# A change to a kernel

A Trainium2 kernel in raw Bass. Each change is traced through the code before it is run; then its result is given, and at the end why.

## The inputs

From the reference program:

~~~python
D_MODEL = 1024
BATCH = 1
SEQ = 256
DEPTH = 1
DEC_BATCH = 1
DEC_SEQ = 64
PAST_LEN = 128
CHUNK = 64
QBLOCK = 128
GLA_HEADS = 4
GLA_DK = D_MODEL // 8
GLA_DV = D_MODEL // 4
GLA_LOW_RANK = 16
GLA_TAU = 16.0
SB_HEADS = 16
SB_DH = D_MODEL // SB_HEADS
N_GROUPS = 4
EXPERTS_PER_GROUP = 8
N_EXPERTS = N_GROUPS * EXPERTS_PER_GROUP
TOP_K_IN_GROUP = 2
EXPERT_FF = D_MODEL // 2
DEEPNORM_ALPHA = (2.0 * DEPTH) ** 0.25
DEEPNORM_BETA = (8.0 * DEPTH) ** -0.25
LN_EPS = 1e-5
GLA_QK = GLA_HEADS * GLA_DK
GLA_V = GLA_HEADS * GLA_DV
SB_W = SB_HEADS * SB_DH
IN_SPLITS = (GLA_QK, GLA_QK, GLA_V, GLA_V, GLA_LOW_RANK, SB_W, SB_W, SB_W, D_MODEL, D_MODEL)
IN_WIDTH = sum(IN_SPLITS)
IN_OFFSETS = tuple(int(o) for o in np.cumsum(IN_SPLITS)[:-1])
kernel_name = "streaming_gla_stickbreak_hmoe"
~~~

The reference program's inputs, by name, type and shape:

~~~text
x_prompt: float32 [1, 256, 1024]
x_sample: float32 [1, 64, 1024]
cache_sb_k: float32 [1, 1, 128, 16, 64]
cache_sb_v: float32 [1, 1, 128, 16, 64]
state_gla: float32 [1, 1, 4, 128, 256]
c_prompt: float32 [1, 1024]
c_sample: float32 [1, 1024]
w_cond: float32 [1, 1024, 6144]
b_cond: float32 [1, 6144]
w_in: float32 [1, 1024, 8208]
w_gla_a2: float32 [1, 16, 512]
b_gla_a: float32 [1, 512]
gla_norm_g: float32 [1, 4, 256]
w_branch_a: float32 [1, 1024, 1024]
w_branch_b: float32 [1, 1024, 1024]
w_out: float32 [1, 1024, 1024]
ln1_g: float32 [1, 1024]
ln1_b: float32 [1, 1024]
w_group: float32 [1, 1024, 4]
b_group: float32 [1, 4]
w_router: float32 [1, 1024, 32]
b_router: float32 [1, 32]
w_exp_gate: float32 [1, 32, 1024, 512]
w_exp_up: float32 [1, 32, 1024, 512]
w_exp_down: float32 [1, 32, 512, 1024]
ln2_g: float32 [1, 1024]
ln2_b: float32 [1, 1024]
~~~

## The kernel

This version passes the check below. Parts that the changes do not touch are left out, as marked.

~~~python
from contextlib import ExitStack
import concourse.bass as bass
from concourse import mybir
F32 = mybir.dt.float32
F32R = mybir.dt.float32r
BF16 = mybir.dt.bfloat16
I32 = mybir.dt.int32
ALU = mybir.AluOpType
ACT = mybir.ActivationFunctionType
AXX = mybir.AxisListType.X
P = 128
D = 1024
KT = D // P
SEQ, DSEQ, PAST = 256, 64, 128
T = SEQ + DSEQ
TR = (128, 128, 64)
TC = (slice(0, 128), slice(128, 256), slice(256, 320))
GH, DK, DV = 4, 128, 256
# ... lines 19 to 21 left out
E = NG * EPG
FF = 512
FT = FF // P
EPS = 1e-5
ALPHA = 2.0 ** 0.25
# ... lines 27 to 33 left out
CB = 512
CW = KT * CB
DENSE_RING = 2
HI_SLOT, COND_SLOT = 2, 3
# ... lines 38 to 45 stand in the diff
    groups, chunks, turns = [], [], []
    def chunk(matrix, col, slot=None):
        if slot is None:
            slot = sum(c[2] < DENSE_RING for c in chunks) % DENSE_RING
        chunks.append((matrix, col, slot))
    def cond(c, slot=None):
# ... lines 52 to 58 left out
    def project(name, i, matrix, first, engine="act"):
# ... lines 60 to 70 left out
    for name, first, n in (("qa", 0, 4), ("ka", 512, 4), ("va", 1024, 8)):
# ... lines 72 to 74 left out
    for name, first in (("qb", 3088), ("kb", 4112), ("vb", 5136)):
# ... lines 76 to 79 left out
    for name, first in (("ga", 2048), ("gta", 6160), ("gtb", 7184)):
        for i in range(KT):
            project(name, i, "in", first)
            if n % 3 == 1:
# ... lines 84 to 97 stand in the diff
    return sum(g[2] == engine for g in GROUPS[:upto + 1])
def build(nc, a, out):
    ctx = ExitStack()
    with ctx:
        def sb(name, shape, dt=F32, stack=ctx):
            return stack.enter_context(nc.sbuf_tensor(name, shape, dt))
        def sem(name):
            return ctx.enter_context(nc.semaphore(name))
        ident = sb("ident", [P, P])
        ones = sb("ones", [P, P])
# ... lines 108 to 124 left out
        mod = sb("mod", [P, 6 * KT, 2])
        total = sb("total", [P, GH])
        eps_col = sb("eps_col", [P, 1])
        stats = sb("stats", [P, 12, 12])
        mv = sb("mv", [P, 12, 2])
# ... lines 130 to 134 left out
        w_lo = [sb(f"w_lo{i}", [P, KT, CB], F32R, s0_) for i in range(DENSE_RING)]
        w_hi = sb("w_hi", [P, KT, CB], F32R, s0_)
        s0_.close()
        ring = [sb(f"ring{i}", [P, CW]) for i in range(DENSE_RING + 1)]
# ... lines 139 to 148 left out
        s0 = sb("s0", [P, GH, DV], F32, s1)
        s1_ = ExitStack()
        w_lra_hi = sb("w_lra_hi", [P, KT, RANK], F32R, s1_)
# ... lines 152 to 157 stand in the diff
        h_lo1 = sb("h_lo1", [P, KT, T], F32R, s1_)
        s1_.close()
        obT = sb("obT", [P, KT, T], F32, s1)
# ... lines 161 to 166 left out
        s1_ = ExitStack()
# ... lines 168 to 171 left out
        s1_ = ExitStack()
# ... lines 173 to 190 left out
        m_hi = sb("m_hi", [P, KT, T], F32R, s2_)
        m_lo = sb("m_lo", [P, KT, T], F32R, s2_)
# ... lines 193 to 202 left out
        ones_r = sb("ones_r", [P, P], F32R, s2_)
        s2_.close()
        oa_lo = sb("oa_lo", [P, KT, T], F32R, s2)
# ... lines 206 to 214 stand in the diff
        hf = sb("hf", [P, 3, D])
        x2n = hf
        gf_rows = sb("gf_rows", [P, 2, D])
# ... lines 218 to 239 left out
        s4 = ExitStack()
        ln1 = sb("ln1", [P, 2, D], F32, s4)
        s4.close()
        xrow = [sb(f"xrow{i}", [P, CB]) for i in range(3)]
        xg = hf[:, 1, 0:CB].rearrange("p (q c s) -> p q c s", q=4, c=2)
        gs = hf[:, 0, 0:FF]
# ... lines 246 to 251 stand in the diff
        ybuf = nc.dram_tensor("expert_rows", [4 * T, CB], F32, kind="Internal").ap()
        hbuf = nc.dram_tensor("expert_inputs", [2 * T, CB], F32, kind="Internal").ap()
        bank = [ctx.enter_context(nc.psum_tensor(f"bank{i}", [P, 512], F32)) for i in range(8)]
        names = """const_ready rows_in x_in lra_in misc_in vecs_in x1_in cols_t silu_ready mod_ready xn_ready xn_t xt_ready
            h_dve h_act h_pool hi_ready lo_ready lra_hi lra_lo h_moved ob_hi_ready ob_lo_ready cond_in
# ... lines 257 to 263 stand in the diff
            scattered1 scattered2 index_ps weighted summed_pool gated_pool comb_in0 comb_in1 comb_in2 vcol_ready
            pcol_ready fin_ready stored act_chain dve_chain pool_chain gla_stored rstd_ready nrm_sum pe_passed
            pool_passed""".split()
        S = {n: sem(n) for n in names}
# ... lines 268 to 271 left out
            def add(self, ins):
                self.n += 1
                return ins.then_inc(self.s, 1)
            def done(self):
                self.eng.wait_ge(self.s, self.n)
        def consumed(i):
            return S["proj_ready"], max(n for n, g in enumerate(GROUPS) if g[3] == i) + 1
        USED = ("gu_ps", "gu_ps", "down_ps")
        def arrived(i):
            slot = DENSE[i][2]
            return (S["cond_in"] if slot == COND_SLOT else chunk_in[slot]), 16 * sum(c[2] == slot for c in DENSE[:i + 1])
# ... lines 283 to 293 stand in the diff
            def expert_chunk(e, q, slot):
                s = chunk_in[slot]
                dst = ring[slot]
                if q < 2:
                    w = (a["w_exp_gate"], a["w_exp_up"])[q][0]
                    src = w[bass.ds(e, 1)].rearrange("e (p k) n -> p (e k n)", k=KT)
                    sp.dma_start(dst[:, :], src).then_inc(s, 16)
                else:
                    src = a["w_exp_down"][0][bass.ds(e, 1)].rearrange("e (p f) n -> p (e f n)", f=FT)
                    sp.dma_start(dst[:, :], src).then_inc(s, 16)
            sp.dma_start(rows[0:8, :], a["c_prompt"].rearrange("a (k p) -> (a k) p", p=P)).then_inc(S["rows_in"], 16)
            sp.dma_start(rows[8:16, :], a["c_sample"].rearrange("a (k p) -> (a k) p", p=P)).then_inc(S["rows_in"], 16)
            sp.dma_start(rows[16:64, :], a["b_cond"].rearrange("a (k p) -> (a k) p", p=P)).then_inc(S["rows_in"], 16)
# ... lines 307 to 312 stand in the diff
            for i in sorted(range(ND), key=freed):
                name, c0, slot = DENSE[i]
                before = [n for n in range(i) if DENSE[n][2] == slot]
                if before:
                    sp.wait_ge(*consumed(before[-1]))
# ... lines 318 to 341 stand in the diff
                        sp.wait_ge(S[USED[q]], it * 3 + (r + 1))
                        expert_chunk(it * 3 + (3 + r), q, base(r) + q)
            for e in (30, 31):
                for q in range(3):
                    sp.wait_ge(S[USED[q]], e - 2)
                    expert_chunk(e, q, base(e) + q)
            sp.wait_ge(S["plan_ready"], 1)
            n_over = sp.value_load(plan_i[0:1, 2 * OVER:2 * OVER + 1], min_val=0, max_val=OVER)
            with sp.If(n_over > 0):
                with sp.Fori(0, n_over) as i:
                    e = sp.value_load(plan_i[0:1, bass.ds(i, 1)], min_val=0, max_val=E - 1)
                    for q in range(3):
                        sp.wait_ge(S[USED[q]], i + E)
# ... lines 355 to 359 left out
        def _(pool):
# ... lines 361 to 413 left out
            for j in range(ROUNDS):
                ch.done()
                lo, hi = E * j, E * j + E
# ... lines 417 to 423 left out
            def rest(upto):
                while rests[0] < min(upto, len(PROJECTIONS)):
                    n = rests[0]
                    slot, c = DENSE[GROUPS[PROJECTIONS[n]][3]][2], slice((n % 4) * P, (n % 4 + 1) * P)
                    raw = ring[slot][:, :].rearrange("p (k n) -> p k n", k=KT)
                    pool.wait_ge(S["hi_ready"], n + 1)
                    pool.tensor_tensor(w_lo[slot][:, :, c], raw[:, :, c], w_hi[:, :, c].bitcast(F32), ALU.subtract)\
                        .then_inc(S["lo_ready"], 1)
                    rests[0] += 1
# ... lines 433 to 455 left out
            pool.dma_start(x1[:, 0:2, :], a["x_prompt"][0].rearrange("(t p) d -> p t d", p=P)).then_inc(S["x1_in"], 16)
            pool.dma_start(x1[0:64, 2, :], a["x_sample"][0]).then_inc(S["x1_in"], 16)
            rest(PROJECTIONS.index(group_index("ba", 0)) + 3)
            pool.dma_start(w_route[:, :, 0:NG], a["w_group"][0].rearrange("(k p) n -> p k n", p=P)).then_inc(S["x1_in"], 16)
            pool.dma_start(w_route[:, :, NG:NG + E], a["w_router"][0].rearrange("(k p) n -> p k n", p=P)).then_inc(S["x1_in"], 16)
# ... lines 461 to 470 stand in the diff
                    pool.wait_ge(S["xg_t"], n - 2)
                if not isinstance(n, int):
                    pool.sem_inc(S["pool_passed"], 1)
# ... lines 474 to 483 left out
            pool.wait_ge(S["norm_ready"], 3)
# ... lines 485 to 492 left out
            with pool.Fori(0, (E - 3) // 6) as it:
                for r in range(1, 7):
                    gather(it * 6 + (r + 2), (r + 2) % 6, (r + 2) % 3, True)
                    scatter(it * 6 + r, r % 6, r % 3)
# ... lines 497 to 502 stand in the diff
            pool.dma_start(ln2[:, 1, :], a["ln2_b"][0].partition_broadcast(P)).then_inc(S["vecs_in"], 16)
            scatter(E - 1, (E - 1) % 6, (E - 1) % 3)
            pool.wait_ge(S["plan_ready"], 1)
            n_over = pool.value_load(plan_i[0:1, 2 * OVER:2 * OVER + 1], min_val=0, max_val=OVER)
            with pool.If(n_over > 0):
                with pool.Fori(0, n_over) as i:
# ... lines 509 to 526 left out
            pool.tensor_tensor(y1, y1, gf_rows[:, 0, :], ALU.mult).then_inc(S["gated_pool"], 1)
        @block.scalar
        def _(act):
# ... lines 530 to 540 left out
            def take(name, i):
                n = g[0]
                assert GROUPS[n][:2] == (name, i)
                src = bank[n % PROJ_BANKS]
                act.wait_ge(S["proj_ready"], n + 1)
# ... lines 546 to 562 left out
                elif name in ("vat", "vbt"):
                    dst = va if name == "vat" else vb
                    X.activation(dst[:, 0:2, i * P:i * P + P], src[:, 0:2 * P].rearrange("p (t d) -> p t d", t=2), ACT.Copy)
                    ins = X.activation(dst[0:64, 2, i * P:i * P + P], src[0:64, 2 * P:3 * P], ACT.Copy)
                else:
                    dst = {"ga": ga, "gta": gta, "gtb": gtb}[name]
# ... lines 569 to 579 left out
            act.wait_ge(S["nrm_sum"], 1)
# ... lines 581 to 587 left out
            X.activation(w_lra_hi[:, :, :], w_lra[:, :, :], ACT.Copy).then_inc(S["lra_hi"], 1)
            def modulate(k):
                for g_, c in ((0, slice(0, SEQ)), (1, slice(SEQ, T))):
                    ch.add(X.activation(htmp[k][:, c], htmp[k][:, c], ACT.Identity, bias=mod[:, k, g_:g_ + 1],
                                        scale=mod[:, KT + k, g_:g_ + 1]))
# ... lines 593 to 603 left out
            def high(n):
                if n >= len(PROJECTIONS):
                    return
                i = GROUPS[PROJECTIONS[n]][3]
                c = slice((n % 4) * P, (n % 4 + 1) * P)
                act.wait_ge(*arrived(i))
                if n >= 4:
                    act.wait_ge(S["proj_ready"], PROJECTIONS[n - 4] + 1)
                raw = ring[DENSE[i][2]][:, :].rearrange("p (k n) -> p k n", k=KT)
                X.activation(w_hi[:, :, c], raw[:, :, c], ACT.Copy).then_inc(S["hi_ready"], 1)
# ... lines 614 to 618 left out
            def log_gate(t):
# ... lines 620 to 625 left out
                X.activation(la[0:n, t, :], la[0:n, t, :], ACT.Ln, bias=1.0).then_inc(S["exp_ready"], 1)
# ... lines 627 to 653 left out
            act.wait_ge(S["taken_act"], taken_count(group_index("vbt", 7), "act"))
# ... lines 655 to 664 left out
            act.wait_ge(S["nrm_sum"], 2)
            deviation(0, 12)
            def soft(h):
# ... lines 668 to 675 left out
                X.activation(b[:, :], b[:, :], ACT.Ln, bias=1.0).then_inc(S["l_ready"], 1)
# ... lines 677 to 695 left out
            first = PROJECTIONS.index(g[0])
            act.wait_ge(S["proj_ready"], g[0])
            for j in range(KT):
                act.wait_ge(S["o_taken"], j + 1)
                X.activation(ob_hi[:, j, :], obT[:, j, :], ACT.Copy).then_inc(S["ob_hi_ready"], 1)
            high(first + 3)
            act.wait_ge(S["taken_act"], g[0])
            X.activation(gtb[:, :, :], gtb[:, :, :], ACT.Sigmoid).then_inc(S["sig_ready"], 1)
            X.activation(ga[:, :, :], ga[:, :, :], ACT.Silu).then_inc(S["sig_ready"], 1)
            high(first + 4)
            X.activation(gta[:, :, :], gta[:, :, :], ACT.Sigmoid).then_inc(S["sig_ready"], 1)
            for j in range(KT):
                if j >= 2:
                    high(first + 3 + j)
                act.wait_ge(S["oa_ready"], j + 1)
                X.activation(oa_hi[:, j, :], ga[:, j, :], ACT.Copy).then_inc(S["oa_hi_ready"], 1)
# ... lines 712 to 753 stand in the diff
            act.wait_ge(S["ex_in"], 2)
            X.activation(r1[:, 5, :], r1[:, 4, :], ACT.Exp).then_inc(S["ex_out"], 1)
            def silu(n):
                act.wait_ge(S["gu_ps"], n + 1)
                X.activation(gs[SLOTS:P, :], bank[1][0:SLOTS, :], ACT.Silu).then_inc(S["gs_ready"], 1)
            def rows_out(n, b, before):
                act.wait_ge(S["down_ps"], n + 1)
                if before is not None:
                    act.wait_ge(S[f"scattered{b}"], before * 16)
                X.activation(ystage[b][:, :], bank[3][:, :], ACT.Copy).then_inc(S["ys_ready"], 1)
            def step(n, b, before):
                silu(n)
                rows_out(n, b, before)
# ... lines 767 to 777 stand in the diff
            n_over = act.value_load(plan_i[0:1, 2 * OVER:2 * OVER + 1], min_val=0, max_val=OVER)
            with act.If(n_over > 0):
                with act.Fori(0, n_over) as i:
# ... lines 781 to 785 left out
            for t in range(3):
                m = TR[t]
                act.wait_ge(S[f"comb_in{t}"], 16)
                for k in range(2 if t == 1 else 1):
                    y = comb[t][0:m, k * D:k * D + D]
                    X.activation(y, y, ACT.Copy, scale=wts[0:m, k, t:t + 1]).then_inc(S["weighted"], 1)
            for i, t in enumerate(LAST_ORDER):
                act.wait_ge(S["nrm_sum"], 9 + i)
                deviation(t, 1)
            for i, t in enumerate(LAST_ORDER):
                act.wait_ge(S["fin_ready"], i + 1)
                dst = out["y_prompt"][0][t * P:t * P + P, :] if t < 2 else out["y_sample"][0]
                act.dma_start(dst, x1[0:TR[t], t, :]).then_inc(S["stored"], 16)
            act.wait_ge(S["stored"], 16 * 5)
        @block.tensor
        def _(pe):
            mm = nc.tensor.matmul
            cur = [0]
            def chunk():
                while DENSE[cur[0]][0] != "cond":
                    cur[0] += 1
                i = cur[0]
                pe.wait_ge(*arrived(i))
                cur[0] += 1
                return (cond_slot if DENSE[i][2] == COND_SLOT else ring[DENSE[i][2]])[:, :].rearrange("p (k n) -> p k n", k=KT)
            pe.wait_ge(S["const_ready"], 1)
            pe.wait_ge(S["rows_in"], 64)
            nc.tensor.transpose(bank[7][:, 0:72], rows[0:72, :], ident[0:72, 0:72]).then_inc(S["cols_t"], 1)
            g = [0]
            def free_bank():
                n = g[0]
                if n >= PROJ_BANKS:
                    who = GROUPS[n - PROJ_BANKS][2]
                    pe.wait_ge(S["taken_act" if who == "act" else "taken_dve"], taken_count(n - PROJ_BANKS, who))
                return bank[n % PROJ_BANKS]
            def close(ins):
                g[0] += 1
                ins.then_inc(S["proj_ready"], 1)
# ... lines 824 to 831 left out
            def cond_turn():
                n = max(i for i in range(g[0]) if GROUPS[i][0] == "cr")
                pe.wait_ge(S["taken_act"], taken_count(n, "act"))
# ... lines 835 to 840 left out
            def value_turn(name, i):
                pe.wait_ge(S["taken_act"], taken_count(group_index(name[:2], i), "act"))
# ... lines 843 to 871 left out
            def feat(x_hi, x_lo):
                n = PROJECTIONS.index(g[0])
                b = free_bank()
                pe.wait_ge(S["lo_ready"], n + 1)
                close(three(b[:, 0:T], slice((n % 4) * P, (n % 4 + 1) * P), w_hi, w_lo[DENSE[GROUPS[g[0]][3]][2]], x_hi, x_lo))
# ... lines 877 to 996 left out
            def rest(h):
                z, s = bank[4 + h % 4], (sp_hi[h % 2], sp_lo[h % 2])
                pe.wait_ge(S["sp_ready"], h + 1)
                for part in s:
                    mm(z[:, :], tri_r[:, :], part[:, :], start=False, stop=False, skip_group_check=True)
                for i, part in enumerate(s):
                    mm(z[:, 128:256], ones_r[:, :], part[:, 256:384], start=False, stop=False, skip_group_check=True)
                    last = mm(z[:, 384:448], ones_r[:, :], part[:, 448:512], start=False, stop=(i == 1), skip_group_check=True)
                last.then_inc(S["rest_ready"], 1)
# ... lines 1006 to 1050 left out
            for i in range(KT):
# ... lines 1052 to 1055 left out
                if i % 2:
                    pe.wait_ge(S["gfr_in"], i // 2 + 1)
                    if i == 1:
                        pe.wait_ge(S["kb_tok"], 6)
                    else:
                        pe.wait_ge(S["gf_ready"], i // 2)
                    mm(bank[5][:, :], ones[:, :], diag[:, :], start=True, stop=True).then_inc(S["gfr_ps"], 1)
                if i == 0:
                    pe.wait_ge(S["on_ready"], 1)
                if i >= 2:
                    pe.wait_ge(S["oa_ready"], i - 1)
                else:
                    pe.wait_ge(S["o_taken"], KT)
                for t in range(3):
                    n = TR[t]
                    last = nc.tensor.transpose(bank[3 + i % 2][:, TC[t]], on[0:n, t, i * P:i * P + P], ident[0:n, 0:n])
                last.then_inc(S["on_t"], 1)
            pe.wait_ge(S["gf_ready"], 4)
            pe.wait_ge(S["oa_lo_ready"], KT)
# ... lines 1075 to 1094 stand in the diff
                    last = nc.tensor.transpose(b[0:TR[t], j * P:j * P + P], h2T[:, 4 * c + j, TC[t]], ident[:, :])
                last.then_inc(S["hb_t"], 1)
            def turn_norm(t):
                m = TR[t]
                pe.wait_ge(S["norm_ready"], t + 1)
                if t == 2:
                    pe.wait_ge(S["h2_act"], 2)
                for c in range(2):
                    for j in range(4):
                        k = 4 * c + j
                        last = nc.tensor.transpose(bank[NORM_BANKS[t][c]][:, j * P:j * P + m],
                                                   x2n[0:m, t, k * P:k * P + P], ident[0:m, 0:m])
                    last.then_inc(S["norm_t"], 1)
            def logits(t):
                for k in range(KT):
                    last = mm(bank[0][0:NG + E, TC[t]], w_route[:, k, :], h2T[:, k, TC[t]], start=(k == 0),
                              stop=(k == KT - 1), skip_group_check=True)
# ... lines 1112 to 1135 stand in the diff
                for u in range(t):
                    mm(r, ones_b[:, :], chosen[:, u, :], start=(u == 0), stop=False)
                mm(r, tri_b[:, :], chosen[:, t, :], start=(t == 0), stop=True)
            for t in range(3):
# ... lines 1140 to 1144 left out
            def index(n):
                pe.wait_ge(S["onehot_ready"], n + 1)
                if not isinstance(n, int) or n:
                    pe.wait_ge(S["sidx_ready"], n)
                for t in range(3):
                    m = TR[t]
                    last = mm(bank[5][:, 0:2], onehot[0:m, t, :], vcol[0:m, t, :], start=(t == 0), stop=(t == 2))
                last.then_inc(S["index_ps"], 1)
# ... lines 1153 to 1197 left out
            index(0)
            index(1)
            pe.wait_ge(S["pick_ready"], 1)
            mm(bank[4][:, 64:64 + OVER], q_rep[:, :], pick[:, :], start=True, stop=True)
            mm(bank[4][0:1, 96:96 + OVER], q_iota[:, 0:1], pick[:, :], start=True, stop=True)
# ... lines 1203 to 1214 stand in the diff
            turn_hidden(E - 1)
            down(E - 1, base(E - 1), last_use)
            n_over = pe.value_load(plan_i[0:1, 2 * OVER:2 * OVER + 1], min_val=0, max_val=OVER)
            with pe.If(n_over > 0):
                with pe.Fori(0, n_over) as i:
# ... lines 1220 to 1229 left out
        def _(dve):
            V = nc.vector
            ch = Chain(dve, S["dve_chain"])
            def tile_stats(i0, src, n):
                for c in range(2):
                    ch.add(V.bn_stats(stats[0:n, i0, 6 * c:6 * c + 6], src[:, c * 512:c * 512 + 512]))
                ch.done()
                return V.bn_aggr(mv[0:n, i0, :], stats[0:n, i0, :])
# ... lines 1238 to 1256 left out
            last.then_inc(S["nrm_sum"], 1)
# ... lines 1258 to 1264 left out
            def take_mod(first, n):
# ... lines 1266 to 1270 left out
                V.tensor_scalar(mod[:, 32:40, :], mod[:, 32:40, :], 1.0, None, ALU.add).then_inc(S["mod_ready"], 1)
            for i in range(4):
                dve.wait_ge(S["xn_t"], i + 1)
                for r in range(2):
                    V.tensor_copy(pd[r][:, i, 0:SEQ], bank[3 + i][:, r * SEQ:r * SEQ + SEQ]).then_inc(S["xt_ready"], 1)
# ... lines 1276 to 1280 left out
            for j in range(2):
                dve.wait_ge(S["taken_act"], taken_count(group_index("ct", 2 + j), "act"))
# ... lines 1283 to 1287 left out
                first = KT + 4 * j
                V.tensor_scalar(mod[:, first:first + 4, :], mod[:, first:first + 4, :], 1.0, None, ALU.add)\
                    .then_inc(S["mod_ready"], 1)
                dve.wait_ge(S["mod_ready"], j + 1)
# ... lines 1292 to 1316 left out
            def log_decay(n):
                bl, br, mid = halves(bt, n)
                dl, dr, _ = halves(pd[n % 2], n)
# ... lines 1320 to 1323 left out
            def decayed(n):
                dl, dr, _ = halves(pd[n % 2], n)
# ... lines 1326 to 1328 left out
            def masked(n):
# ... lines 1330 to 1336 left out
                for t in range(2):
                    dst = acc[:, t, :, :] if n == 0 else mtmp[:, t, :].rearrange("p (h t) -> p h t", h=GH)
                    last = V.tensor_tensor(dst, bank[3 + t][:, :].rearrange("p (h t) -> p h t", h=GH),
                                           mask.to_broadcast([P, GH, P]), ALU.mult)
                if n < 7:
                    dst = acc[0:64, 2, :, 0:64] if n == 0 else mtmp_s[:, :, :]
# ... lines 1343 to 1362 left out
            V.tensor_tensor(pd[1][:, :, 0:DSEQ], pd[1][:, :, 0:DSEQ], qa[:, :, SEQ:T], ALU.mult).then_inc(S["qe_ready"], 1)
            for t in range(3):
                dve.wait_ge(S["ke_t"], t + 1)
                V.tensor_copy(ket[0:TR[t], t, :], bank[3 + t][0:TR[t], :]).then_inc(S["ket_ready"], 1)
# ... lines 1367 to 1397 left out
            V.tensor_tensor(mv[:, :, 1], mv[:, :, 1], mv[:, :, 0], ALU.add).then_inc(S["nrm_sum"], 1)
            def soft_sum(h):
# ... lines 1400 to 1402 left out
                sp, hi = sp_[h % 2][:, :], sp_hi[h % 2][:, :]
# ... lines 1404 to 1408 left out
                V.tensor_tensor(sp_lo[h % 2][:, :], sp, hi.bitcast(F32), ALU.subtract).then_inc(S["sp_ready"], 1)
# ... lines 1410 to 1427 left out
            def take_keys(n):
                t, c = divmod(n, 2)
                dve.wait_ge(S["kb_t"], n + 1)
                V.tensor_copy(kbtok[0:TR[t], t, c * 512:c * 512 + 512], bank[5 + n % 3][0:TR[t], :]).then_inc(S["kb_tok"], 1)
# ... lines 1432 to 1438 left out
            dve.wait_ge(S["taken_act"], taken_count(group_index("ct", 11), "act"))
            take_mod(16, 32)
            ch.add(V.tensor_copy(ones_b[:, :], ones[:, :]))
            ch.add(V.tensor_copy(tri_b[:, :], tri_strict[:, :]))
            ch.add(V.memset(lg[:, :, :], 0.0))
# ... lines 1444 to 1450 stand in the diff
                V.tensor_tensor(oa_lo[:, j, :], ga[:, j, :], oa_hi[:, j, :].bitcast(F32), ALU.subtract)\
                    .then_inc(S["oa_lo_ready"], 1)
            def m_rest(j):
                dve.wait_ge(S["m_hi_ready"], j + 1)
                V.tensor_tensor(m_lo[:, j, :], gta[:, j, :], m_hi[:, j, :].bitcast(F32), ALU.subtract)\
                    .then_inc(S["m_lo_ready"], 1)
# ... lines 1457 to 1463 stand in the diff
            for j in range(KT):
                n = g0 + j
                dve.wait_ge(S["proj_ready"], n + 1)
                V.tensor_tensor(gtb[:, j, :], bank[n % PROJ_BANKS][:, 0:T], gtb[:, j, :], ALU.mult).then_inc(S["taken_dve"], 1)
# ... lines 1468 to 1470 left out
                if j == 0:
                    dve.wait_ge(S["sig_ready"], 2)
                dve.wait_ge(S["on_t"], j + 1)
                V.scalar_tensor_tensor(out=ga[:, j, :], in0=bank[3 + j % 2][:, 0:T], scalar=cols[:, 64 + j:65 + j],
                                       in1=ga[:, j, :], op0=ALU.mult, op1=ALU.mult).then_inc(S["oa_ready"], 1)
# ... lines 1476 to 1479 left out
            dve.wait_ge(S["sig_ready"], 3)
            for j in range(KT):
                n = g0 + KT + j
                dve.wait_ge(S["proj_ready"], n + 1)
                ins = V.tensor_tensor(gta[:, j, :], bank[n % PROJ_BANKS][:, 0:T], gta[:, j, :], ALU.mult)
                ins.then_inc(S["taken_dve"], 1)
                dve.wait_ge(S["taken_dve"], KT + j + 1)
                V.tensor_tensor(gta[:, j, :], gta[:, j, :], gtb[:, j, :], ALU.add).then_inc(S["m_ready"], 1)
# ... lines 1488 to 1512 stand in the diff
                ch.add(V.scalar_tensor_tensor(out=v, in0=v, scalar=mv[0:m, t, 0:1], in1=vec[0:m, 0, :],
                                              op0=ALU.subtract, op1=ALU.mult))
                reciprocal(n, t, 1)
# ... lines 1516 to 1521 stand in the diff
            def normed(t, n):
                m = TR[t]
# ... lines 1524 to 1538 stand in the diff
                for j in range(4):
                    k = 4 * c + j
                    last = V.tensor_scalar(h2T[:, k, TC[2]], bank[NORM_BANKS[2][c]][:, j * P:j * P + TR[2]],
                                           mod[:, 32 + k, 1:2], mod[:, 24 + k, 1:2], ALU.mult, ALU.add)
                last.then_inc(S["h2_dve"], 1)
            dve.wait_ge(S["lgt_ps"], 1)
            V.tensor_scalar(lgT, bank[0][0:NG + E, 0:T], b_route[:, 0:1], None, ALU.add).then_inc(S["lgt_ready"], 1)
            dve.wait_ge(S["lg_ps"], 3)
            for t in range(3):
                V.tensor_copy(lg[0:TR[t], t, :], bank[1][0:TR[t], 40 * t:40 * t + NG + E]).then_inc(S["lg_ready"], 1)
# ... lines 1549 to 1562 left out
            V.tensor_tensor(r4[0][:, :, :], gl, wide(r1[:, 0, :], NG), ALU.subtract).then_inc(S["ex_in"], 1)
# ... lines 1564 to 1573 left out
            V.tensor_tensor(r1[:, 4, :], r1[:, 2, :], r1[:, 1, :], ALU.subtract).then_inc(S["ex_in"], 1)
# ... lines 1575 to 1593 left out
            def one_hots(n, e, shift):
# ... lines 1595 to 1598 left out
                src = pos[:, :, bass.ds(e, 1)].rearrange("p t e -> p (t e)")
                if shift is None:
                    V.tensor_copy(pcol[:, :], src).then_inc(S["pcol_ready"], 1)
                else:
                    V.tensor_scalar(pcol[:, :], src, shift, None, ALU.subtract).then_inc(S["pcol_ready"], 1)
# ... lines 1604 to 1677 left out
                tile_stats(t, x1[0:m, t, :], m).then_inc(S["nrm_sum"], 1)
# ... lines 1679 to 1703 left out
~~~

## The check

Each version is built for the chip and then run in the instruction-level simulator with its race detector on. The run must end, and the outputs must be finite and agree with the reference within bounds. A version can fail by a data race, a semaphore race, a deadlock, NaN or inf, wrong values, a read of memory that it has not written, or a refusal by the build. The simulator fills memory that was never written with NaN and refuses most reads of bytes that still belong to an earlier tile. The race detector takes semaphore waits and drains, with what follows from them, as order. Queue order serves between TensorE's matmuls and transposes, except in the row-tile case below; on another engine it does not order a compute instruction's write after an earlier compute instruction's read, whatever the distance. It also counts as data races, when nothing orders them, two engines on one PSUM bank and 32-partition quadrant, reads included; two matmuls from different row tiles of one tiling mode into one bank and quadrant; and two Pool instructions in which different Q7 cores both read or both write the same 16 partitions, the cores being counted from each operand's start partition. A wait on an engine's compute instruction covers its earlier compute instructions. Most reads of SBUF or PSUM bytes last written under another tensor's name are refused, padding included.

## Change 1, to the kernel above

~~~diff
--- before.py
+++ after.py
@@ -38,8 +38,9 @@
 RING = 9
 LAST_ORDER = (0, 2, 1)
 LEVELS = 8
-NORM_BANKS = ((3, 4), (1, 2), (3, 4))
-NORM_ORDER = (0, 1, 3, 2, 4, 5)
+OUT_SLOTS = (7, 8)
+NORM_BANKS = ((3, 4), (5, 6), (3, 4))
+ROW_BANKS = (7, 1, 2)
 COND_ORDER = (0, 2, 1, 3)
 EXTRA = ("cr", "ct", "vat", "vbt")
 def projection_groups():
@@ -84,14 +85,18 @@
                 cond(4 + n // 3, COND_SLOT)
             n += 1
     turned()
-    for name in ("bb", "ba", "out"):
+    for name in ("bb", "ba"):
         for i in range(KT):
             project(name, i, name, 0, "dve")
+    for c in range(2):
+        chunk("out", c * CB, OUT_SLOTS[c])
+    for n in range(6):
+        groups.append(("out", n, "dve", len(chunks) - 2 + n % 2))
     return groups, chunks
 GROUPS, DENSE = projection_groups()
 ND = len(DENSE)
 PROJ_BANKS = 3
-PROJECTIONS = [n for n, g in enumerate(GROUPS) if g[0] not in EXTRA + ("lra",)]
+PROJECTIONS = [n for n, g in enumerate(GROUPS) if g[0] not in EXTRA + ("lra", "out")]
 def group_index(name, i):
     return [g[:2] for g in GROUPS].index((name, i))
 def taken_count(upto, engine):
@@ -152,6 +157,9 @@
         s1_.close()
         mtmp = sb("mtmp", [P, 2, 512], F32, s1)
         mtmp_s = sb("mtmp_s", [DSEQ, GH, DSEQ], F32, s1)
+        s1_ = ExitStack()
+        out_lo = [sb(f"out_lo{i}", [P, KT, CB], F32R, s1_) for i in range(2)]
+        s1_.close()
         h_hi = sb("h_hi", [P, KT, T], F32R, s1)
         on = sb("on", [P, 3, D], F32, s1)
         s1_ = ExitStack()
@@ -206,9 +214,9 @@
         kbtok = sb("kbtok", [P, 3, D], F32, s2)
         s2.close()
         s3 = ExitStack()
+        for i in range(2):
+            sb(f"unused{i}", [P, KT, T], F32, s3)
         h2T = sb("h2T", [P, KT, T], F32, s3)
-        sb("unused", [P, KT, T], F32, s3)
-        gmT = sb("gmT", [P, KT, T], F32, s3)
         s3.close()
         ring += [sb(f"ring{i}", [P, CW]) for i in range(DENSE_RING + 1, RING)]
         x1 = sb("x1", [P, 3, D])
@@ -246,6 +254,8 @@
         ystage = [sb(f"ystage{i}", [P, CB]) for i in range(3)]
         he = sb("he", [P, FT, SLOTS])
         diag = ystage[1]
+        diag_f = hf[:, 2, 0:512]
+        gm_rows = gf_rows
         lgT = ystage[0][0:NG + E, 0:T]
         comb = [ring[3 + t // 2][:, (t % 2) * 2 * D:(t % 2 + 1) * 2 * D] for t in range(3)]
         ln2 = ring[5][:, 0:2 * D].rearrange("p (a d) -> p a d", a=2)
@@ -257,7 +267,7 @@
             proj_ready taken_act taken_dve xla_ps la_ready b_ps b_ready dec_ready exp_ready pd_ready lev_ps
             lev_taken lev_added kd_ready ke_ready ke_t ket_ready st_ps st_ready qe_ready go_ps go_ready ck_t
             ck_ready z_ready l_ready sp_ready rest_ready w_ready o_ready o_taken kb_t kb_tok on_ready on_t
-            oa_ready oa_hi_ready oa_lo_ready sig_ready m_ready m_hi_ready m_lo_ready gm_t gm_added norm_ready
+            wo_hi wo_lo_pool wo_lo_dve oa_ready oa_hi_ready oa_lo_ready sig_ready m_ready m_hi_ready m_lo_ready norm_ready
             norm_t hf_out gathered0 gathered1 gathered2 sidx_ready h2_dve h2_act lgt_ps lgt_ready lg_ps lg_ready ex_in ex_out rank_in rank_ps hb_t hb_ready
             flag_ready xr_ps pick_ready plan_ps plan_ready gfr_in gfr_ps gf_ready onehot_ready
             xg_t xg_ready gu_ps gs_ready hrow_ready he_t he_ready down_ps ys_ready scattered0
@@ -283,11 +293,16 @@
         def base(e):
             return 3 * (-e % 3)
         def expert_use(s, turn):
-            before = sum(c[2] == s for c in DENSE) if s <= HI_SLOT else 0
+            before = sum(c[2] == s for c in DENSE) if s != COND_SLOT else 0
             return 16 * (before + turn + 1)
         USES = [len(range(b, E, 3)) for b in range(3)]
         SRC = {"cond": a["w_cond"][0], "in": a["w_in"][0], "ba": a["w_branch_a"][0], "bb": a["w_branch_b"][0],
                "out": a["w_out"][0]}
+        def out_piece(q):
+            c, cols_ = q // 4, slice(q % 4 * P, q % 4 * P + P)
+            raw = ring[OUT_SLOTS[c]][:, :].rearrange("p (k n) -> p k n", k=KT)
+            return raw[:, :, cols_], out_hi[c][:, :, cols_], out_lo[c][:, :, cols_]
+        out_hi = (w_lo[0], w_hi)
         block = ctx.enter_context(nc.Block())
         @block.sync
         def _(sp):
@@ -307,6 +322,8 @@
             sp.dma_start(rows[64:72, :], a["gla_norm_g"].rearrange("a h (j p) -> (a h j) p", p=P)).then_inc(S["rows_in"], 16)
             def freed(i):
                 before = [n for n in range(i) if DENSE[n][2] == DENSE[i][2]]
+                if DENSE[i][2] in OUT_SLOTS:
+                    return group_index("bb", KT - 1) + 1
                 if DENSE[i][2] == COND_SLOT and len(before) == 1:
                     return group_index("ga", 0)
                 return consumed(before[-1])[1] if before else 0
@@ -318,24 +335,26 @@
                 if slot == COND_SLOT and len(before) == 1:
                     sp.wait_ge(S["go_ps"], 6)
                     sp.wait_ge(S["st_ready"], 4)
+                if slot in OUT_SLOTS:
+                    sp.wait_ge(S["proj_ready"], group_index("bb", KT - 1) + 1)
+                    sp.wait_ge(S["on_t"], KT)
                 src = SRC[name].rearrange("(k p) n -> p k n", p=P)[:, :, c0:c0 + CB]
                 dst = cond_slot if slot == COND_SLOT else ring[slot]
                 sp.dma_start(dst[:, :].rearrange("p (k n) -> p k n", k=KT), src).then_inc(arrived(i)[0], 16)
-            sp.wait_ge(S["proj_ready"], group_index("bb", KT - 1) + 1)
-            sp.wait_ge(S["on_t"], KT)
+            sp.wait_ge(S["proj_ready"], group_index("ba", KT - 1) + 1)
+            expert_chunk(0, 1, 1)
+            expert_chunk(2, 2, 5)
+            sp.wait_ge(S["stored"], 32)
+            expert_chunk(1, 0, 6)
+            sp.wait_ge(*consumed(ND - 2))
+            expert_chunk(0, 0, 0)
             expert_chunk(1, 1, 7)
+            sp.wait_ge(*consumed(ND - 1))
+            expert_chunk(0, 2, 2)
             expert_chunk(1, 2, 8)
-            for q in range(3):
-                sp.wait_ge(*consumed(max(n for n in range(ND) if DENSE[n][2] == q) if q < DENSE_RING else ND - 1))
-                expert_chunk(0, q, q)
-            sp.wait_ge(S["stored"], 32)
-            sp.wait_ge(*consumed(ND - 1))
-            expert_chunk(1, 0, 6)
-            sp.wait_ge(S["gm_t"], 6)
+            expert_chunk(2, 0, 3)
+            sp.wait_ge(S["hb_t"], 6)
             expert_chunk(2, 1, 4)
-            expert_chunk(2, 2, 5)
-            sp.wait_ge(S["hb_t"], 6)
-            expert_chunk(2, 0, 3)
             with sp.Fori(0, E // 3 - 1) as it:
                 for r in range(3):
                     for q in range(3):
@@ -461,10 +480,20 @@
             rest(PROJECTIONS.index(group_index("ba", 0)) + 4)
             pool.dma_start(b_route[0:NG, :], a["b_group"].rearrange("a n -> n a")).then_inc(S["x1_in"], 16)
             pool.dma_start(b_route[NG:NG + E, :], a["b_router"].rearrange("a n -> n a")).then_inc(S["x1_in"], 16)
-            rest(PROJECTIONS.index(group_index("out", 0)))
+            rest(len(PROJECTIONS))
             pool.dma_start(ln1[:, 0, :], a["ln1_g"][0].partition_broadcast(P)).then_inc(S["vecs_in"], 16)
             pool.dma_start(ln1[:, 1, :], a["ln1_b"][0].partition_broadcast(P)).then_inc(S["vecs_in"], 16)
-            rest(len(PROJECTIONS))
+            for q in range(6):
+                pool.wait_ge(S["wo_hi"], q + 1)
+                raw, hi, lo = out_piece(q)
+                pool.tensor_tensor(lo, raw, hi.bitcast(F32), ALU.subtract).then_inc(S["wo_lo_pool"], 1)
+            def gate_diagonals(n):
+                g_, c = divmod(n, 2)
+                if n:
+                    pool.wait_ge(S["gfr_ps"], 4 + n)
+                pool.tensor_tensor(diag_f.rearrange("p (j i) -> p j i", j=4), ident[:, :].unsqueeze(1).to_broadcast([P, 4, P]),
+                                   mod[:, 40 + 4 * c:44 + 4 * c, g_].unsqueeze(2).to_broadcast([P, 4, P]), ALU.mult)\
+                    .then_inc(S["gfr_in"], 1)
             def gather(n, r, b, before):
                 pool.wait_ge(S["sidx_ready"], n + 1)
                 if before:
@@ -497,6 +526,8 @@
             for n in range(1 + (E - 3) // 6 * 6, E - 2):
                 gather(n + 2, (n + 2) % 6, (n + 2) % 3, True)
                 scatter(n, n % 6, n % 3)
+                if n >= E - 6:
+                    gate_diagonals(n - (E - 6))
             scatter(E - 2, (E - 2) % 6, (E - 2) % 3)
             pool.wait_ge(S["down_ps"], E - 2)
             pool.dma_start(ln2[:, 0, :], a["ln2_g"][0].partition_broadcast(P)).then_inc(S["vecs_in"], 16)
@@ -712,42 +743,50 @@
             act.wait_ge(S["kb_tok"], 6)
             act.dma_start(out["sb_k_prompt"][0, 0].rearrange("(t p) h d -> p t (h d)", p=P), kbtok[:, 0:2, :]).then_inc(S["stored"], 16)
             act.dma_start(out["sb_k_sample"][0, 0].rearrange("s h d -> s (h d)"), kbtok[0:64, 2, :]).then_inc(S["stored"], 16)
+            def high_out(q):
+                raw, hi, _ = out_piece(q)
+                act.wait_ge(*arrived(ND - 2 + q // 4))
+                act.wait_ge(S["proj_ready"], group_index("ba", 3 if q < 4 else q) + 1)
+                X.activation(hi, raw, ACT.Copy).then_inc(S["wo_hi"], 1)
             for j in range(KT):
-                high(first + KT + 3 + j)
+                if j < 5:
+                    high(first + KT + 3 + j)
+                for q in {4: (0,), 5: (1, 2), 6: (3, 4), 7: (5, 6)}.get(j, ()):
+                    high_out(q)
                 if j == 0:
                     act.wait_ge(S["oa_lo_ready"], KT)
                 act.wait_ge(S["m_ready"], j + 1)
                 X.activation(m_hi[:, j, :], gta[:, j, :], ACT.Copy).then_inc(S["m_hi_ready"], 1)
-            for j in range(KT - 3):
-                high(first + 2 * KT + 3 + j)
-            def modulated(t):
+            high_out(7)
+            def modulated(t, c):
                 g_, m = t // 2, TR[t]
-                for c in range(2):
-                    act.wait_ge(S["norm_t"], 2 * t + c + 1)
-                    for j in range(4):
-                        k = 4 * c + j
-                        last = X.activation(h2T[:, k, TC[t]], bank[NORM_BANKS[t][c]][:, j * P:j * P + m], ACT.Identity,
-                                            bias=mod[:, 24 + k, g_:g_ + 1], scale=mod[:, 32 + k, g_:g_ + 1])
-                    last.then_inc(S["h2_act"], 1)
+                act.wait_ge(S["norm_t"], 2 * t + c + 1)
+                for j in range(4):
+                    k = 4 * c + j
+                    last = X.activation(h2T[:, k, TC[t]], bank[NORM_BANKS[t][c]][:, j * P:j * P + m], ACT.Identity,
+                                        bias=mod[:, 24 + k, g_:g_ + 1], scale=mod[:, 32 + k, g_:g_ + 1])
+                last.then_inc(S["h2_act"], 1)
             def modulated_rows(n):
                 t, c = divmod(n, 2)
                 act.wait_ge(S["hb_t"], n + 1)
                 dst = hf[0:TR[t], t, :].rearrange("r (b p q) -> r p b q", b=2, q=4)[:, 64 * c:64 * c + 64]
-                X.activation(dst, bank[5 + n % 3][0:TR[t], :].rearrange("r (p b q) -> r p b q", b=2, q=4), ACT.Copy)\
+                X.activation(dst, bank[ROW_BANKS[n % 3]][0:TR[t], :].rearrange("r (p b q) -> r p b q", b=2, q=4), ACT.Copy)\
                     .then_inc(S["hb_ready"], 1)
                 if c:
                     act.wait_ge(S["hb_ready"], n + 1)
                     act.dma_start(hbuf[2 * P * t:2 * P * t + 2 * TR[t], :].rearrange("(p c) d -> p (c d)", c=2),
                                   hf[0:TR[t], t, :]).then_inc(S["hf_out"], 16)
-            for n, i in enumerate(NORM_ORDER):
+            def deviate(n, i):
                 act.wait_ge(S["nrm_sum"], 3 + n)
                 deviation(i, 1)
-                if i == 4:
-                    modulated(0)
-            modulated_rows(0)
-            modulated_rows(1)
-            modulated(1)
-            for n in range(2, 6):
+            for n, i in enumerate((0, 3, 1, 4, 2)):
+                deviate(n, i)
+            modulated(0, 0)
+            modulated(0, 1)
+            modulated(1, 0)
+            deviate(5, 5)
+            modulated(1, 1)
+            for n in range(6):
                 modulated_rows(n)
             act.wait_ge(S["ex_in"], 1)
             X.activation(r4[1][:, :, :], r4[0][:, :, :], ACT.Exp).then_inc(S["ex_out"], 1)
@@ -767,11 +806,16 @@
             act.wait_ge(S["hf_out"], 48)
             for e in range(3):
                 step(e, e, None)
-            with act.Fori(0, (E - 4) // 3) as it:
+            with act.Fori(0, (E - 7) // 3) as it:
                 for r in range(3, 6):
                     step(it * 3 + r, r % 3, it + 1)
-            for e in range(3 + (E - 4) // 3 * 3, E - 1):
+            for e in range(3 + (E - 7) // 3 * 3, E - 1):
                 step(e, e % 3, e // 3)
+                if e >= E - 5:
+                    n = e - (E - 5)
+                    act.wait_ge(S["gfr_ps"], 5 + n)
+                    X.activation(gf_rows[:, n // 2, n % 2 * 512:n % 2 * 512 + 512], bank[0][:, :], ACT.Copy)\
+                        .then_inc(S["gf_ready"], 1)
             silu(E - 1)
             rows_out(E - 1, (E - 1) % 3, (E - 1) // 3)
             act.wait_ge(S["plan_ready"], 1)
@@ -1075,20 +1119,20 @@
             for i in range(KT):
                 feat(oa_hi, oa_lo)
             pe.wait_ge(S["m_lo_ready"], KT)
-            for i in range(KT):
-                feat(m_hi, m_lo)
             for n in range(6):
                 t, c = divmod(n, 2)
-                b = bank[5 + n % 3]
-                pe.wait_ge(S["taken_dve"], 2 * KT + 4 * c + 4)
-                if n >= 3:
-                    pe.wait_ge(S["gm_added"], n - 2)
-                for j in range(4):
-                    last = nc.tensor.transpose(b[0:TR[t], j * P:j * P + P], gmT[:, 4 * c + j, TC[t]], ident[:, :])
-                last.then_inc(S["gm_t"], 1)
+                b = free_bank()[0:TR[t], :]
+                if n < 2:
+                    pe.wait_ge(S["wo_lo_pool"], 4 + 2 * c)
+                    pe.wait_ge(S["wo_lo_dve"], 2 * c)
+                for k in range(KT):
+                    mm(b, m_hi[:, k, TC[t]], out_hi[c][:, k, :], start=(k == 0), stop=False)
+                    mm(b, m_lo[:, k, TC[t]], out_hi[c][:, k, :], start=False, stop=False)
+                    last = mm(b, m_hi[:, k, TC[t]], out_lo[c][:, k, :], start=False, stop=(k == KT - 1))
+                close(last)
             def turn_modulated(n):
                 t, c = divmod(n, 2)
-                b = bank[5 + n % 3]
+                b = bank[ROW_BANKS[n % 3]]
                 if n >= 3:
                     pe.wait_ge(S["hb_ready"], n - 2)
                 for j in range(4):
@@ -1112,24 +1156,25 @@
                 return last
             pe.wait_ge(S["x1_in"], 96)
             turn_norm(0)
+            turn_norm(1)
+            pe.wait_ge(S["taken_dve"], taken_count(group_index("out", 5), "dve"))
             pe.wait_ge(S["h2_act"], 2)
             logits(0)
-            pe.wait_ge(S["gm_added"], 6)
             turn_modulated(0)
             turn_modulated(1)
-            turn_norm(1)
-            turn_norm(2)
             pe.wait_ge(S["h2_act"], 4)
             logits(1)
+            turn_norm(2)
+            turn_modulated(2)
+            turn_modulated(3)
             pe.wait_ge(S["h2_dve"], 2)
             logits(2).then_inc(S["lgt_ps"], 1)
-            turn_modulated(2)
             pe.wait_ge(S["lgt_ready"], 1)
             for t in range(3):
                 nc.tensor.transpose(bank[1][0:TR[t], 40 * t:40 * t + NG + E], lgT[:, TC[t]], ident[0:NG + E, 0:NG + E])\
                     .then_inc(S["lg_ps"], 1)
-            for n in range(3, 6):
-                turn_modulated(n)
+            turn_modulated(4)
+            turn_modulated(5)
             pe.wait_ge(S["rank_in"], 1)
             for t in range(3):
                 r = bank[1][:, E * t:E * t + E]
@@ -1203,12 +1248,18 @@
             mm(bank[4][0:1, 128:129], flags[:, 0:1], ones[:, 0:1], start=True, stop=True).then_inc(S["plan_ps"], 1)
             turn_rows(0, 0, 16)
             step(0, 0, lambda s: expert_use(s, 0), 1, 16)
-            with pe.Fori(0, (E - 5) // 3) as it:
+            with pe.Fori(0, (E - 8) // 3) as it:
                 for r in range(1, 4):
                     step(it * 3 + r, base(r), lambda s, r=r: it * 16 + expert_use(s, r // 3),
                          (r + 1) % 3, it * 16 + 16 * ((r + 1) // 3 + 1))
-            for e in range(1 + (E - 5) // 3 * 3, E - 1):
+            for e in range(1 + (E - 8) // 3 * 3, E - 1):
                 step(e, base(e), lambda s, e=e: expert_use(s, e // 3), (e + 1) % 3, 16 * ((e + 1) // 3 + 1), e < E - 2)
+                if e >= E - 5:
+                    n = e - (E - 5)
+                    pe.wait_ge(S["gfr_in"], 5 + n)
+                    if n:
+                        pe.wait_ge(S["gf_ready"], 4 + n)
+                    mm(bank[0][:, :], ones[:, :], diag_f, start=True, stop=True).then_inc(S["gfr_ps"], 1)
             last_use = lambda s: expert_use(s, (E - 1) // 3)
             pe.wait_ge(S["plan_ready"], 1)
             gate_up(E - 1, base(E - 1), last_use)
@@ -1444,7 +1495,7 @@
             def diagonals(n):
                 g_, c = divmod(n, 2)
                 V.tensor_tensor(diag[:, :].rearrange("p (j i) -> p j i", j=4), ident[:, :].unsqueeze(1).to_broadcast([P, 4, P]),
-                                mod[:, 40 + 4 * c:44 + 4 * c, g_].unsqueeze(2).to_broadcast([P, 4, P]), ALU.mult)\
+                                mod[:, 16 + 4 * c:20 + 4 * c, g_].unsqueeze(2).to_broadcast([P, 4, P]), ALU.mult)\
                     .then_inc(S["gfr_in"], 1)
             def oa_rest(j):
                 dve.wait_ge(S["oa_hi_ready"], j + 1)
@@ -1457,7 +1508,7 @@
             def take_gate_rows(n):
                 g_, c = divmod(n, 2)
                 dve.wait_ge(S["gfr_ps"], n + 1)
-                V.tensor_copy(gf_rows[:, g_, c * 512:c * 512 + 512], bank[5][:, :]).then_inc(S["gf_ready"], 1)
+                V.tensor_copy(gm_rows[:, g_, c * 512:c * 512 + 512], bank[5][:, :]).then_inc(S["gf_ready"], 1)
             diagonals(0)
             dve.wait_ge(S["sig_ready"], 1)
             g0 = group_index("bb", 0)
@@ -1488,25 +1539,23 @@
                 if j:
                     m_rest(j - 1)
             m_rest(KT - 1)
-            dve.wait_ge(S["mod_ready"], 3)
-            for j in range(KT):
-                n = g0 + 2 * KT + j
-                src = bank[n % PROJ_BANKS]
+            for q in (6, 7):
+                dve.wait_ge(S["wo_hi"], q + 1)
+                raw, hi, lo = out_piece(q)
+                V.tensor_tensor(lo, raw, hi.bitcast(F32), ALU.subtract).then_inc(S["wo_lo_dve"], 1)
+            dve.wait_ge(S["x1_in"], 96)
+            def residual(t, c):
+                m, n, h = TR[t], g0 + 2 * KT + 2 * t + c, slice(c * 512, c * 512 + 512)
                 dve.wait_ge(S["proj_ready"], n + 1)
-                V.tensor_scalar(gmT[:, j, 0:SEQ], src[:, 0:SEQ], mod[:, 16 + j, 0:1], None, ALU.mult)
-                V.tensor_scalar(gmT[:, j, SEQ:T], src[:, SEQ:T], mod[:, 16 + j, 1:2], None, ALU.mult)\
-                    .then_inc(S["taken_dve"], 1)
-            dve.wait_ge(S["x1_in"], 96)
-            def residual(t):
-                m = TR[t]
-                for c in range(2):
-                    n = 2 * t + c
-                    v = x1[0:m, t, c * 512:c * 512 + 512]
-                    dve.wait_ge(S["gm_t"], n + 1)
-                    V.scalar_tensor_tensor(out=v, in0=v, scalar=ALPHA, in1=bank[5 + n % 3][0:m, :], op0=ALU.mult,
-                                           op1=ALU.add).then_inc(S["gm_added"], 1)
-                dve.wait_ge(S["gm_added"], 2 * t + 2)
-                tile_stats(t, x1[0:m, t, :], m).then_inc(S["nrm_sum"], 1)
+                V.tensor_tensor(hf[0:m, t, h], bank[n % PROJ_BANKS][0:m, :], gm_rows[0:m, t // 2, h], ALU.mult)                    .then_inc(S["taken_dve"], 1)
+                dve.wait_ge(S["taken_dve"], taken_count(n, "dve"))
+                ch.add(V.scalar_tensor_tensor(out=x1[0:m, t, h], in0=x1[0:m, t, h], scalar=ALPHA, in1=hf[0:m, t, h],
+                                              op0=ALU.mult, op1=ALU.add))
+                ch.done()
+                ch.add(V.bn_stats(stats[0:m, t, 6 * c:6 * c + 6], x1[0:m, t, h]))
+                if c:
+                    ch.done()
+                    V.bn_aggr(mv[0:m, t, :], stats[0:m, t, :]).then_inc(S["nrm_sum"], 1)
             def affine(t, n, vec):
                 m = TR[t]
                 v = x1[0:m, t, :]
@@ -1516,6 +1565,7 @@
                 return V.scalar_tensor_tensor(out=v, in0=v, scalar=rstd[0:m, t:t + 1], in1=vec[0:m, 1, :],
                                               op0=ALU.mult, op1=ALU.add)
             def mixed(t, n):
+                dve.wait_ge(S["nrm_sum"], n)
                 ch.add(affine(t, n, ln1))
                 ch.done()
                 tile_stats(3 + t, x1[0:TR[t], t, :], TR[t]).then_inc(S["nrm_sum"], 1)
@@ -1524,15 +1574,18 @@
                 reciprocal(n, 3 + t, 1)
                 V.tensor_scalar(x2n[0:m, t, :], x1[0:m, t, :], mv[0:m, 3 + t, 0:1], rstd[0:m, 3 + t:4 + t],
                                 ALU.subtract, ALU.mult).then_inc(S["norm_ready"], 1)
-            residual(0)
-            residual(1)
+            residual(0, 0)
+            residual(0, 1)
             dve.wait_ge(S["vecs_in"], 32)
             mixed(0, 3)
-            residual(2)
-            mixed(1, 4)
-            normed(0, 5)
-            mixed(2, 6)
-            normed(1, 7)
+            residual(1, 0)
+            normed(0, 4)
+            residual(1, 1)
+            mixed(1, 5)
+            residual(2, 0)
+            normed(1, 6)
+            residual(2, 1)
+            mixed(2, 7)
             normed(2, 8)
             for c in range(2):
                 dve.wait_ge(S["norm_t"], 5 + c)
~~~

### Trace

1. The hunks, in order.
 - Constants: `NORM_BANKS` for tile 1 becomes (5, 6), `ROW_BANKS = (7, 1, 2)` and `OUT_SLOTS = (7, 8)` are new.
 - Groups: "out" becomes six row-major groups (t, c) on DVE, outside PROJECTIONS.
 - Buffers: `out_lo` (2 × 16 KiB per partition, overlaid in `s1_`), `gmT` removed, `h2T` moved, `diag_f` in `hf[:, 2]`, `gm_rows = gf_rows`.
 - Semaphores: `wo_hi`, `wo_lo_pool`, `wo_lo_dve` are new; `gm_t`, `gm_added` go.
 - `expert_use` counts slots 7 and 8; `out_piece` uses `w_lo[0]`, `w_hi` as high parts.
 - SP: out chunks into slots 7 and 8, expert prefetches reordered.
 - Pool: six low pieces, then `gate_diagonals` late in the expert loop.
 - ACT: `high_out`, new order of deviations, modulation and row copies from `ROW_BANKS`, late gate rows.
 - PE: out matmuls with `m_hi` stationary, new order of norm, modulated and logits turns, late gate matmuls on bank 0.
 - DVE: diagonals from mod 16, `gm_rows`, low pieces 6 and 7, `residual(t, c)`, new order.

2. Out pieces. `high_out(q)` waits `arrived(ND - 2 + q // 4)` and ba 3 (q < 4) or ba q. For q = 4 the target is `w_hi` columns 0:128, last used by ba 4, which is waited for; q = 7 uses columns 384:512, last used by ba 7. For q < 4 the target is `w_lo[0]`, after ba 3, so ba's first chunk is through with either slot. Whether the second ba chunk uses slot 0 follows from chunk counts partly left out; since "ba" has two chunks taken alternately, and the wait names ba 3, the first would be on slot 0. That count is not printed in full.

3. Are the low pieces complete before PE uses them? For c = 0 PE waits `wo_lo_pool` 4; for c = 1 it waits `wo_lo_pool` 6 and `wo_lo_dve` 2. Pool does q 0..5 and DVE 6, 7. Counts match. The high parts are covered, since each low piece waits for `wo_hi` q + 1.

4. Do the out matmuls find free banks? `free_bank` waits for the group three earlier on `taken_dve`, banks 0 to 2. `residual` increments `taken_dve` once per group, so the third group waits for ba's taker or out 0, and so on. The output `[0:TR[t], :]` is 512 fp32 columns, exactly one bank. Closed.

5. Deadlock over `nrm_sum`? It stands at 2 before. DVE: residual(0,1) gives 3, mixed(0) 4, residual(1,1) 5, mixed(1) 6, residual(2,1) 7, mixed(2) 8. ACT's `deviate` takes stats 0, 3, 1, 4, 2 at 3..7, then 5 at 8, matching. ACT's `modulated(0, 0)` waits `norm_t` 1, for which PE needs all six out groups and `norm_ready` 1; the out groups need DVE takes, `m_lo_ready` and the low pieces, whose high parts ACT writes before `modulated(0, 0)`, and DVE's needs from ACT up to `normed(1, 6)` are met before. PE's `turn_norm(1)` needs `norm_ready` 2, given after deviation 4. Then `h2_act` 4 needs deviate(5), `nrm_sum` 8, which DVE reaches by itself with deviation 2. No cycle appears.

6. The removed `mod_ready` 3 wait on DVE: ACT and DVE read mod 32..39 later. The write of those columns precedes many DVE compute instructions whose increments are waited on, and a wait on an engine's compute instruction covers its earlier compute instructions. Closed.

7. Bank traffic of the norm turns. `turn_norm(0)` writes 3, 4; their last readers were the `on` products, covered by `oa_ready` through the `oa_lo_ready` wait. `turn_norm(1)` writes 5, 6: bank 5 was read by the gate-row copies, covered by `gf_ready` 4; bank 6 by the key copies, earlier on DVE. `turn_norm(2)` reuses 3, 4 after `h2_act` 2. Closed.

8. Bank traffic of the modulated rows. `b = bank[ROW_BANKS[n % 3]]`: n = 0..5 gives banks 7, 1, 2, 7, 1, 2. The only wait inside is `hb_ready` n − 2 for n ≥ 3: 1, 2, 3. Before the first, `taken_count(group_index("out", 5), "dve")` frees banks 0 to 2.

9. Bank 1 also serves the logit turn: `nc.tensor.transpose(bank[1][0:TR[t], 40 * t:40 * t + NG + E], ...)`, three of them. Can they meet ACT's `modulated_rows(1)`, which reads bank 1 after `hb_t` 2? PE's waits up to there are `h2_act` 4, `norm_ready` 3, `hb_ready` 1 (from n = 3), `h2_dve` 2, `lgt_ready` 1. The read of bank 1 raises `hb_ready` to 2. `h2_act` 4 is raised before any row copy on ACT; `h2_dve` and `lgt_ready` come from DVE, whose printed waits there are `norm_t` and `lgt_ps`, which do not wait for ACT's second row copy. So nothing orders the PE write of columns 0..115 after ACT's read of all 512 columns.

10. The same bank in the other direction. DVE waits `lg_ps` 3 and then runs `V.tensor_copy(lg[0:TR[t], t, :], bank[1][0:TR[t], 40 * t:...]).then_inc(S["lg_ready"], 1)`. On PE, right after the three transposes, comes `turn_modulated(4)`: bank 1, columns 0:512, waiting only `hb_ready` 2. That counts ACT copies, not DVE's. No PE wait on `lg_ready` stands between. The PE write and the DVE read thus touch the same bytes of bank 1 and quadrant with no order. In the earlier text the rows used banks 5, 6 and 7, so the two uses were apart; there `rank_in` came before the next write of bank 1.

11. What the Trainium skill's PSUM page states fits this: two engines on one bank and quadrant at once raise a collision, and the chip does not arbitrate. The check counts the pair as a data race, unordered accesses sufficing.

12. Remaining places, briefly. PE waits `rank_in` before the rank products in bank 1; whether that puts them after all row copies rests on left-out lines. Late gate matmuls on bank 0 wait `gfr_in` and, from the second on, `gf_ready`; `gf_ready` thresholds 5..7 follow the four early ones. The expert-loop counts: PE's Fori runs (32 − 8) // 3 = 8 trips, e = 1..24, then 25..30, with gate matmuls for e = 27..30; ACT's trips are 25 // 3 = 8, e = 3..26, then 27..30. They agree.

13. Weighing. The missing order on bank 1 (steps 9 and 10) is present on every schedule, because no chain of waits links DVE's logit copies to `turn_modulated(4)`, nor ACT's second row copy to the logit transposes. No earlier hang or build refusal was found on the printed lines. A wrong logit table could follow, but the detector should report the unordered PSUM accesses first. The forecast is a data race.

Verdict before the run: it fails with a data race (chance of passing: 4 in 100).

### Result

The version failed with a data race.

~~~text
PsumBankConflict: PSUM bank conflict (core 0): PE WRITE(bank1) and the earlier Activation READ(bank1) both use PSUM bank 1, partitions 0-31, and nothing orders them: the earlier instruction is Activation instruction #386 and engine PE is only synchronized with Activation instructions through #385.
Prior Instruction I-1675 : ACT Activation wait:S[hb_t]>=2 out=[dt.float32@hf_set+256:[[3072, 128], [4, 64], [512, 2], [1, 4]]] in=[dt.float32@bank1_set:[[512, 128], [1, 512]], 0, 1, 0] func=ActivationFunctionType.Copy  update:S[hb_ready]++1
Current Instruction I-5275 :  PE Matmult wait:S[lgt_ready]>=1 out=[dt.float32@bank1_set:[[512, 128], [1, 36]]] in=[dt.float32@ident_set:[[128, 36], [1, 36]], dt.float32@ystage0_set:[[512, 36], [1, 128]]] start_tensor_calc=True stop_tensor_calc=True is_transpose=True tile_size=(64, 128) tile_position=(0, 0)  update:S[lg_ps]++1
~~~

## Trying a fix

Step 9 found this: the logit transpose, PE I-5275, writes bank 1 waiting only `lgt_ready`, unordered after ACT I-1675, which reads it and raises `hb_ready`. Step 10's missing wait on `lg_ready`, and the rank products' reliance on `rank_in` from left-out lines, need repair too.

~~~diff
--- before.py
+++ after.py
@@ -1171,10 +1171,13 @@
             logits(2).then_inc(S["lgt_ps"], 1)
             pe.wait_ge(S["lgt_ready"], 1)
+            pe.wait_ge(S["hb_ready"], 2)
             for t in range(3):
                 nc.tensor.transpose(bank[1][0:TR[t], 40 * t:40 * t + NG + E], lgT[:, TC[t]], ident[0:NG + E, 0:NG + E])\
                     .then_inc(S["lg_ps"], 1)
+            pe.wait_ge(S["lg_ready"], 3)
             turn_modulated(4)
             turn_modulated(5)
             pe.wait_ge(S["rank_in"], 1)
+            pe.wait_ge(S["hb_ready"], 6)
             for t in range(3):
                 r = bank[1][:, E * t:E * t + E]
~~~

`hb_ready` 2 covers ACT's read of bank 1, `lg_ready` 3 covers DVE's three logit copies, and `hb_ready` 6 ends all row copies before the rank products. Each count is reached from PE turns issued before its wait, so no cycle should arise. The main risk is a second fault that this one hid, such as the late gate matmuls on bank 0 meeting left-out uses of it in the expert loop. A pass is somewhat more likely than not. Chance of passing: 66 in 100.

The patched version passed the check.

The pass confirms that the waits together order bank 1 for the check, and that no deadlock follows; the patched version was not run on a chip. `hb_ready` 2 and `lg_ready` 3 cure the two printed faults. `hb_ready` 6 was not tested alone: that a wait is needed there is a guess at left-out lines, and the try's words "need repair too" say more than is known. The last row copy that reads bank 1 is `modulated_rows(4)`, which raises `hb_ready` to 5, so 6 is one more than bank 1 asks for.

## Why change 1 failed

The deciding rule is the checker's, which the Trainium skill's PSUM page shares: two engines on one bank and quadrant must be ordered, reads included. It governs step 10's pair too, where DVE reads bank 1 before PE's next row turn writes it.

In the kernel before the change the row turns used `bank[5 + n % 3]`, so no row copy touched bank 1.

A chip is exposed too. That page says the hardware does not arbitrate and a colliding reader mostly gets wrong data; an early transpose could also overwrite rows not yet copied. No run on a chip was made.

The trace in hindsight. The forecast was right. Step 9 decided it: it named the pair, the bank and the value `hb_ready` 1, which covers only the first row copy.

Step 10's second fault also stands in the printed code. It was not reported, since the run stopped at the first pair. The patched version does not have it, because PE waits for `lg_ready` 3 ahead of `turn_modulated(4)`.

Step 2 left the slot of the "ba" chunks open, as the counts are partly left out; the patched version's pass settles that for the check. Step 5's chain without a cycle is borne out by the same pass. Whether `rank_in` puts the rank products after all row copies, which step 12 left open, rests on left-out lines, and the pass does not test it, since the patch adds a wait of its own there.

To carry over. When a change moves PSUM results to other banks, list every other user of each new bank, and check that each use by one engine is ordered after the earlier uses by the others on the same quadrants, reads included. The order may come from a direct wait or through a chain of waits, but the count must cover the last of those uses, not an earlier one on the same semaphore.
